# PSUM bank and SBUF tag assignment for the routing, attention and block-0 filler paths

A Trainium2 kernel in Tile, reviewed for correctness before it was run.

## The reference

~~~python
import jax, jax.numpy as jnp
from jax import lax
import numpy as np
D_MODEL = 1024
BATCH = 1
SEQ = 512
DEPTH = 2
EPS = 1e-6
GLA_HEADS = 4
GLA_DK = 128
GLA_DV = 256
GLA_GATE_RANK = 16
GLA_GATE_TAU = 16.0
GLA_CHUNK = 64
GLA_PROJ = GLA_HEADS * (2 * GLA_DK + 2 * GLA_DV) + GLA_GATE_RANK
SWA_HEADS = 16
SWA_KV_HEADS = 4
SWA_GROUP = SWA_HEADS // SWA_KV_HEADS
SWA_HEAD_DIM = 64
SWA_WINDOW = 128
SWA_BLOCK = 128
ROT_DIM = SWA_HEAD_DIM // 4
ROPE_THETA = 500000.0
PEER_HEADS = 8
PEER_N_KEYS = 128
PEER_EXPERTS = PEER_N_KEYS * PEER_N_KEYS
PEER_TOPK = 16
PEER_QDIM = 256
PEER_BLOCK = 128
kernel_name = "yoco_gla_swa_sink_peer_block"
def rmsnorm(x, g):
    x32 = x.astype(jnp.float32)
    y = x32 * lax.rsqrt(jnp.mean(x32 * x32, axis=-1, keepdims=True) + EPS)
    return (y * g.astype(jnp.float32)).astype(x.dtype)
def modulate(x, g, shift, scale):
    return rmsnorm(x, g) * (1.0 + scale[:, None, :]) + shift[:, None, :]
def rope_tables(positions):
    inv = ROPE_THETA ** (-jnp.arange(0, ROT_DIM, 2, dtype=jnp.float32) / ROT_DIM)
    ang = positions.astype(jnp.float32)[..., None] * inv
    return jnp.cos(ang), jnp.sin(ang)
def apply_partial_rope(x, cos, sin):
    half = ROT_DIM // 2
    xr = x[..., :ROT_DIM].astype(jnp.float32)
    x1, x2 = xr[..., :half], xr[..., half:]
    c = cos[:, :, None, :]
    s = sin[:, :, None, :]
    rot = jnp.concatenate([x1 * c - x2 * s, x2 * c + x1 * s], axis=-1).astype(x.dtype)
    return jnp.concatenate([rot, x[..., ROT_DIM:]], axis=-1)
def gla_mixer(h, w_in, w_g2, b_g2, norm_g, w_out):
    bsz, s_len, _ = h.shape
    H, dk, dv, C = GLA_HEADS, GLA_DK, GLA_DV, GLA_CHUNK
    n_c = s_len // C
    proj = h @ w_in
    q, k, v, og, gl = jnp.split(proj, [H * dk, 2 * H * dk, 2 * H * dk + H * dv, 2 * H * dk + 2 * H * dv], axis=-1)
    log_a = jax.nn.log_sigmoid((gl @ w_g2 + b_g2).astype(jnp.float32)) / GLA_GATE_TAU
    shp = (bsz, n_c, C, H, dk)
    q = q.reshape(shp).astype(jnp.float32) * (dk ** -0.5)
    k = k.reshape(shp).astype(jnp.float32)
    v = v.reshape(bsz, n_c, C, H, dv).astype(jnp.float32)
    b = jnp.cumsum(log_a.reshape(shp), axis=2)
    b_last = b[:, :, -1:]
    q_t = q * jnp.exp(b)
    k_t = k * jnp.exp(-b)
    k_dec = k * jnp.exp(b_last - b)
    scores = jnp.einsum('bnchd,bnmhd->bnhcm', q_t, k_t)
    tri = jnp.tril(jnp.ones((C, C), dtype=bool))
    scores = jnp.where(tri, scores, 0.0)
    o_intra = jnp.einsum('bnhcm,bnmhe->bnche', scores, v)
    dec = jnp.exp(b_last[:, :, 0])
    def step(state, inp):
        q_n, k_n, v_n, d_n = inp
        o_n = jnp.einsum('bchd,bhde->bche', q_n, state)
        state = d_n[..., None] * state + jnp.einsum('bchd,bche->bhde', k_n, v_n)
        return state, o_n
    xs = (jnp.moveaxis(q_t, 1, 0), jnp.moveaxis(k_dec, 1, 0), jnp.moveaxis(v, 1, 0), jnp.moveaxis(dec, 1, 0))
    _, o_inter = lax.scan(step, jnp.zeros((bsz, H, dk, dv), jnp.float32), xs)
    o = (o_intra + jnp.moveaxis(o_inter, 0, 1)).reshape(bsz, s_len, H, dv)
    o = rmsnorm(o, norm_g) * jax.nn.silu(og.reshape(bsz, s_len, H, dv).astype(jnp.float32))
    return (o.reshape(bsz, s_len, H * dv) @ w_out).astype(h.dtype)
def shared_kv(h, kv_w, cos, sin):
    bsz, s_len, _ = h.shape
    kv = h @ kv_w
    k, v = jnp.split(kv, 2, axis=-1)
    k = apply_partial_rope(k.reshape(bsz, s_len, SWA_KV_HEADS, SWA_HEAD_DIM), cos, sin)
    v = v.reshape(bsz, s_len, SWA_KV_HEADS, SWA_HEAD_DIM)
    return k, v
def swa_sink_attention(h, w_q, sinks, w_out, k, v, cos, sin):
    bsz, s_len, _ = h.shape
    P = SWA_BLOCK
    n_b = s_len // P
    q = apply_partial_rope((h @ w_q).reshape(bsz, s_len, SWA_HEADS, SWA_HEAD_DIM), cos, sin)
    q = q.reshape(bsz, n_b, P, SWA_KV_HEADS, SWA_GROUP, SWA_HEAD_DIM)
    def band(t):
        prev = jnp.pad(t, ((0, 0), (P, 0), (0, 0), (0, 0)))[:, :s_len]
        shp = (bsz, n_b, P, SWA_KV_HEADS, SWA_HEAD_DIM)
        return jnp.concatenate([prev.reshape(shp), t.reshape(shp)], axis=2)
    k_band, v_band = band(k), band(v)
    s = jnp.einsum('bnqkgd,bnmkd->bnkgqm', q, k_band).astype(jnp.float32) * (SWA_HEAD_DIM ** -0.5)
    qi = jnp.arange(P)[:, None]
    mi = jnp.arange(2 * P)[None, :]
    rel = qi + P - mi
    in_window = (rel >= 0) & (rel < SWA_WINDOW)
    key_pos = jnp.arange(n_b)[:, None, None] * P - P + mi[None]
    mask = in_window[None] & (key_pos >= 0)
    s = jnp.where(mask[None, :, None, None], s, -jnp.inf)
    sink = sinks.astype(jnp.float32).reshape(SWA_KV_HEADS, SWA_GROUP)[None, None, :, :, None, None]
    m = jnp.maximum(jnp.max(s, axis=-1, keepdims=True), sink)
    p = jnp.exp(s - m)
    probs = p / (jnp.sum(p, axis=-1, keepdims=True) + jnp.exp(sink - m))
    o = jnp.einsum('bnkgqm,bnmkd->bnqkgd', probs, v_band.astype(jnp.float32))
    return (o.reshape(bsz, s_len, SWA_HEADS * SWA_HEAD_DIM) @ w_out).astype(h.dtype)
def peer(h, w_q, subkeys, u_tab, v_tab):
    bsz, s_len, d = h.shape
    half = PEER_QDIM // 2
    tokens = h.reshape(-1, PEER_BLOCK, d)
    def block(xb):
        q = (xb @ w_q).reshape(PEER_BLOCK, PEER_HEADS, PEER_QDIM)
        s1 = jnp.einsum('phd,nd->phn', q[..., :half], subkeys[0])
        s2 = jnp.einsum('phd,nd->phn', q[..., half:], subkeys[1])
        v1, i1 = lax.top_k(s1, PEER_TOPK)
        v2, i2 = lax.top_k(s2, PEER_TOPK)
        cand = (v1[..., :, None] + v2[..., None, :]).reshape(PEER_BLOCK, PEER_HEADS, PEER_TOPK * PEER_TOPK)
        cs, ci = lax.top_k(cand, PEER_TOPK)
        e = (jnp.take_along_axis(i1, ci // PEER_TOPK, axis=-1) * PEER_N_KEYS
             + jnp.take_along_axis(i2, ci % PEER_TOPK, axis=-1))
        g = jax.nn.softmax(cs.astype(jnp.float32), axis=-1)
        u = u_tab[e]
        a = jax.nn.gelu(jnp.einsum('pd,phkd->phk', xb, u).astype(jnp.float32), approximate=False)
        return jnp.einsum('phk,phkd->pd', g * a, v_tab[e].astype(jnp.float32)).astype(xb.dtype)
    return lax.map(block, tokens).reshape(bsz, s_len, d)
def setup_inputs(seed: int = 0) -> dict:
    key = jax.random.key(seed)
    ks = jax.random.split(key, 24)
    n_a = DEPTH // 2
    n_b = DEPTH - n_a
    D = D_MODEL
    f32 = jnp.float32
    def nrm(k, shape, scale):
        return jax.random.normal(k, shape, f32) * scale
    positions = (jax.random.randint(ks[2], (BATCH, 1), 0, 4096, dtype=jnp.int32)
                 + jnp.arange(SEQ, dtype=jnp.int32)[None, :])
    return {
        "x": nrm(ks[0], (BATCH, SEQ, D), 1.0),
        "c": nrm(ks[1], (BATCH, D), 1.0),
        "positions": positions,
        "mod_w": nrm(ks[3], (DEPTH, D, 6 * D), 0.5 * D ** -0.5),
        "mod_b": nrm(ks[4], (DEPTH, 6 * D), 0.02),
        "norm_g": 1.0 + nrm(ks[5], (DEPTH, 2, D), 0.02),
        "gla_w_in": nrm(ks[6], (n_a, D, GLA_PROJ), D ** -0.5),
        "gla_w_g2": nrm(ks[7], (n_a, GLA_GATE_RANK, GLA_HEADS * GLA_DK), GLA_GATE_RANK ** -0.5),
        "gla_b_g2": nrm(ks[8], (n_a, GLA_HEADS * GLA_DK), 0.1),
        "gla_norm_g": 1.0 + nrm(ks[9], (n_a, GLA_DV), 0.02),
        "gla_w_out": nrm(ks[10], (n_a, GLA_HEADS * GLA_DV, D), (GLA_HEADS * GLA_DV) ** -0.5),
        "kv_mod_w": nrm(ks[11], (D, 2 * D), 0.5 * D ** -0.5),
        "kv_mod_b": nrm(ks[12], (2 * D,), 0.02),
        "kv_norm_g": 1.0 + nrm(ks[13], (D,), 0.02),
        "kv_w": nrm(ks[14], (D, 2 * SWA_KV_HEADS * SWA_HEAD_DIM), D ** -0.5),
        "swa_w_q": nrm(ks[15], (n_b, D, SWA_HEADS * SWA_HEAD_DIM), D ** -0.5),
        "swa_sinks": nrm(ks[16], (n_b, SWA_HEADS), 0.5),
        "swa_w_out": nrm(ks[17], (n_b, SWA_HEADS * SWA_HEAD_DIM, D), (SWA_HEADS * SWA_HEAD_DIM) ** -0.5),
        "peer_w_q": nrm(ks[18], (DEPTH, D, PEER_HEADS * PEER_QDIM), D ** -0.5),
        "peer_subkeys": nrm(ks[19], (DEPTH, 2, PEER_N_KEYS, PEER_QDIM // 2), (PEER_QDIM // 2) ** -0.5),
        "peer_u": nrm(ks[20], (DEPTH, PEER_EXPERTS, D), D ** -0.5),
        "peer_v": nrm(ks[21], (DEPTH, PEER_EXPERTS, D), PEER_HEADS ** -0.5),
        "final_norm_g": 1.0 + nrm(ks[22], (D,), 0.02),
    }
def reference(x, c, positions, mod_w, mod_b, norm_g, gla_w_in, gla_w_g2, gla_b_g2, gla_norm_g,
              gla_w_out, kv_mod_w, kv_mod_b, kv_norm_g, kv_w, swa_w_q, swa_sinks, swa_w_out,
              peer_w_q, peer_subkeys, peer_u, peer_v, final_norm_g):
    n_a = DEPTH // 2
    cos, sin = rope_tables(positions)
    c_act = jax.nn.silu(c)
    k_sh, v_sh = None, None
    for l in range(DEPTH):
        mod = c_act @ mod_w[l] + mod_b[l]
        sh1, sc1, g1, sh2, sc2, g2 = jnp.split(mod, 6, axis=-1)
        h = modulate(x, norm_g[l, 0], sh1, sc1)
        if l < n_a:
            y = gla_mixer(h, gla_w_in[l], gla_w_g2[l], gla_b_g2[l], gla_norm_g[l], gla_w_out[l])
        else:
            j = l - n_a
            y = swa_sink_attention(h, swa_w_q[j], swa_sinks[j], swa_w_out[j], k_sh, v_sh, cos, sin)
        x = x + (g1[:, None, :] * y).astype(x.dtype)
        h = modulate(x, norm_g[l, 1], sh2, sc2)
        y = peer(h, peer_w_q[l], peer_subkeys[l], peer_u[l], peer_v[l])
        x = x + (g2[:, None, :] * y).astype(x.dtype)
        if l == n_a - 1:
            kv_mod = c_act @ kv_mod_w + kv_mod_b
            kv_shift, kv_scale = jnp.split(kv_mod, 2, axis=-1)
            k_sh, v_sh = shared_kv(modulate(x, kv_norm_g, kv_shift, kv_scale), kv_w, cos, sin)
    return rmsnorm(x, final_norm_g)
_drawn_inputs = setup_inputs
def setup_inputs(seed=0):
    import zlib
    import numpy as np
    out = dict(_drawn_inputs(seed))
    spreads = {}
    factors = {'norm_g': 3.698,
     'gla_b_g2': 4.578,
     'gla_norm_g': 7.888,
     'kv_mod_b': 8.0,
     'kv_norm_g': 8.0,
     'swa_sinks': 64.0,
     'final_norm_g': 8.078}
    for name, (base, spread) in spreads.items():
        noise = np.random.default_rng([zlib.crc32(name.encode()), seed]).standard_normal(out[name].shape)
        drawn = base * np.exp(spread * noise) if base else spread * noise
        out[name] = __import__('jax').numpy.asarray(drawn.astype(out[name].dtype))
    for name, factor in factors.items():
        out[name] = (out[name] * factor).astype(out[name].dtype)
    return out
~~~

## The kernel before

This version deadlocked:

~~~text
DeadlockException: Deadlock detected!
Tile w_17799 (needed by I-17800, InstDMACopy from kernel.py::97) is waiting for a slot of tag 'gw' of pool 'gb' (bufs=4); all of that tag's slots are held by w_17772, w_17774, w_17776, w_17778.
Tile ps_tr_17698 (needed by I-17699, InstMatmult from kernel.py::713) is waiting for a slot of tag 'pm' of pool 'psa' (bufs=1); all of that tag's slots are held by ps_tr_17692.
Tile pT_17691 (needed by I-17697, InstTensorCopy from kernel.py::714) is waiting for a slot of tag 'gC' of pool 'gf' (bufs=1); all of that tag's slots are held by Qg_17603.
If the tiles on a line above must be live at the same time, raise bufs= for their tag or give some of them another tag.
  line 977, in kernel: with tile.TileContext(nc) as tc:
~~~

Parts that the change does not touch are left out, as marked.

~~~python
import math
from contextlib import ExitStack, contextmanager
import concourse.bass as bass
import concourse.tile as tile
from concourse import mybir
from concourse.bass import ds, ts
from concourse.masks import make_identity
from concourse._compat import with_exitstack
F32 = mybir.dt.float32
F32R = mybir.dt.float32r
F16 = mybir.dt.float16
I32 = mybir.dt.int32
U32 = mybir.dt.uint32
AF = mybir.ActivationFunctionType
ALU = mybir.AluOpType
AX = mybir.AxisListType
PSUM = bass.MemoryType.PSUM
P = 128
D = 1024
KT = 8
S = 512
NB = 4
EPS = 1e-6
HG = 4
DV = 256
CH = 64
NH = 8
NK = 128
TOPK = 16
NE = NK * NK
ROWS = [16, 8, 5, 4, 3, 2, 2, 2] + [1] * 8
NCAND = sum(ROWS)
STARTS = [sum(ROWS[:a]) for a in range(16)]
TD = 384
NBD = 3
TG = 16
OB = 2
NA = 16
GSC = 2.0 ** 14
PACE = [[1.0] * 16 + [2.25] * 16 + [2.9] * 64 + [3.5] * 32, [1.0] * 16 + [2.0] * 16 + [2.3] * 64 + [2.7] * 32]
@with_exitstack
def kernel_body(ctx, tc, x, c_col, pos, mod_w, mod_b, norm_g, w_in, w_gl, w_g2, b_g2, gla_ng, gla_wo,
# ... lines 43 to 45 left out
    const = ctx.enter_context(tc.tile_pool(name="const", bufs=1))
    mid = ctx.enter_context(tc.tile_pool(name="mid", bufs=1))
    dram = ctx.enter_context(tc.tile_pool(name="dram", bufs=1, space=bass.MemoryType.DRAM))
    psa = ctx.enter_context(tc.tile_pool(name="psa", bufs=1, space=PSUM))
# ... lines 50 to 61 left out
    def cload(ap, shape, name, dt=F32):
        t = const.tile(shape, dt, tag=name, name=name)
        nc.sync.dma_start(t, ap)
        return t
    ident = const.tile([P, P], F32, tag="ident", name="ident")
    make_identity(nc, ident)
    ones1 = const.tile([P, 1], F32, tag="ones1", name="ones1")
    nc.vector.memset(ones1, 1.0)
    epsb = const.tile([P, 1], F32, tag="epsb", name="epsb")
    nc.vector.memset(epsb, EPS)
    starts = const.tile([P, 16, TOPK], F16, tag="starts", name="starts")
    for j in range(16):
        nc.gpsimd.memset(starts[:, j, :], float(STARTS[j]))
    iob = const.tile([P, NK, TG], F16, tag="iob", name="iob")
    nc.gpsimd.iota(iob, [[1, NK], [0, TG]], base=0, channel_multiplier=0, allow_small_or_imprecise_dtypes=True)
    c_sb = cload(c_col, [P, KT], "c_sb")
    cs = const.tile([P, KT], F32, tag="cs", name="cs")
# ... lines 79 to 83 left out
    grow = [dram.tile([1, D], F32, name=f"grow{l}", tag=f"grow{l}") for l in range(2)]
    xs = [dram.tile([P, D], F32, name=f"xs{b}", tag=f"xs{b}") for b in range(NB)]
    def ps_tile(env, kind):
        pool, tag, bufs = env.psum[kind]
        if not isinstance(tag, str):
            pool, tag, bufs = tag[env.turn % len(tag)]
            env.turn += 1
        return pool.tile([P, 512], F32, tag=tag, name=f"ps_{kind}", bufs=bufs)
    def stream_w(env, ap):
        pool, tag, n, bufs = env.w
        r = []
        for kt in range(0, KT, n):
            t = pool.tile([P, n, 512], F32, tag=tag, name="w", bufs=bufs)
# ... lines 97 to 99 left out
    def gemv(env, w_ap, ch0, nchunk, b_sb, r):
        for ch in range(ch0, ch0 + nchunk):
            acc = env.tmp.tile([P, 512], F32, tag=env.t2k, name="gacc", bufs=2)
# ... lines 103 to 106 left out
            with tc.high_priority():
                col = ps_tile(env, "tr")
                for q in range(4):
                    nc.tensor.matmul(col[:, q:q + 1], acc[:, ts(q, P)], ones1, start=True, stop=True)
                nc.vector.tensor_tensor(r[:, ts(ch, 4)], col[:, 0:4], b_sb[:, ts(ch, 4)], op=ALU.add)
    def mod_scale(sc, g, name):
        a = const.tile([P, KT], F32, tag=name, name=name)
        nc.vector.scalar_tensor_tensor(a, sc, 1.0, g, op0=ALU.add, op1=ALU.mult)
        return a
    def rstd_of(env, src, n, scr):
        ss = env.small.tile([P, 1], F32, tag="ss", name="ss")
        nc.scalar.activation(scr, src, AF.Square, accum_out=ss)
        sd = env.small.tile([P, 1], F32, tag="sd", name="sd")
        nc.scalar.activation(sd, ss, AF.Sqrt, bias=epsb, scale=1.0 / n)
        r = env.small.tile([P, 1], F32, tag="rs", name="rs")
        nc.vector.reciprocal(r, sd)
        return r
    def modulate_T(env, X, *mods):
        xn = env.big.tile([P, D], F32, tag=env.xn, name="xn")
        r = rstd_of(env, X, D, xn)
        nc.vector.tensor_scalar_mul(xn, X, r)
        for half in range(2):
            pt = ps_tile(env, "tr")
            for q in range(4):
                nc.tensor.transpose(pt[:, ts(q, P)], xn[:, ts(half * 4 + q, P)], ident)
            for m, (A, B, hT) in enumerate(mods):
                for q in range(4):
# ... lines 134 to 140 left out
    def transpose8(env, src, dst):
        for half in range(2):
            pt = ps_tile(env, "tr")
            for q in range(4):
                nc.tensor.transpose(pt[:, ts(q, P)], src[:, ts(half * 4 + q, P)], ident)
            nc.scalar.copy(dst[:, ts(half, 4), :], pt.rearrange("p (k t) -> p k t", t=P))
    def bcast_half(env, col, half, dst):
        pt = ps_tile(env, "tr")
        for q in range(4):
            kt = half * 4 + q
            nc.tensor.matmul(pt[:, ts(q, P)], col[:, kt:kt + 1].to_broadcast([P, P]), ident, start=True, stop=True)
        nc.scalar.copy(dst, pt)
    def gated_add(env, X, half, y, gate):
        t = env.tmp.tile([P, 512], F32, tag=env.t2k, name="ga")
        nc.vector.tensor_tensor(t, y, gate, op=ALU.mult)
        nc.vector.tensor_tensor(X[:, ts(half, 512)], X[:, ts(half, 512)], t, op=ALU.add)
    def rope_tables():
        p_sb = cload(pos, [P, NB], "p_sb", I32)
        pf = const.tile([P, NB], F32, tag="pf", name="pf")
        nc.vector.tensor_copy(pf, p_sb)
        inv = const.tile([P, KT], F32, tag="inv", name="inv")
# ... lines 162 to 164 left out
        ang = const.tile([P, NB, 8], F32, tag="ang", name="ang")
# ... lines 166 to 176 left out
        k = const.tile([P, NB, 8], F32, tag="kk", name="kk")
# ... lines 178 to 182 left out
        t = const.tile([P, NB, 8], F32, tag="angt", name="angt")
        nc.vector.tensor_scalar(t, ang, -lim, lim, op0=ALU.max, op1=ALU.min)
        sn = const.tile([P, NB, 8], F32, tag="sn", name="sn")
        nc.scalar.activation(sn, t, AF.Sin)
        c2 = const.tile([P, NB, 8], F32, tag="c2", name="c2")
# ... lines 188 to 190 left out
        co = const.tile([P, NB, 8], F32, tag="co", name="co")
        nc.scalar.activation(co, c2, AF.Sin)
        return co, sn
    def rope(env, t, nh, b):
# ... lines 195 to 198 left out
        r = [env.small.tile([P, nh, 8], F32, tag=f"rope{i}", name=f"rope{i}", bufs=1) for i in range(4)]
# ... lines 200 to 206 left out
    def split_w(env, ap):
        pool, n, bufs = env.w3
        for kt in range(0, KT, n):
            t = pool.tile([P, n, 512], F32, tag="w3", name="w3", bufs=bufs)
            nc.sync.dma_start(t, ap[kt // 4, :, kt % 4:kt % 4 + n, :])
            H = pool.tile([P, n, 512], F32R, tag="w3H", name="w3H", bufs=bufs)
            L = pool.tile([P, n, 512], F32R, tag="w3L", name="w3L", bufs=bufs)
# ... lines 214 to 223 left out
    def gla(mod, mod_first, mod_more, finish):
        left = ExitStack()
        gq = left.enter_context(tc.tile_pool(name="gq", bufs=1, reuse_waits="tile"))
        def mm_tile():
            return ps_tile(env, "mm")
        qt = gq.tile([P, HG, S], F32, name="qt")
        kt_ = gq.tile([P, HG, S], F32, name="kt_")
        kd = gq.tile([P, NB, HG, P], F32, name="kd")
        dec = gq.tile([P, HG, S // CH], F32, name="dec")
        V = gq.tile([P, NB, D], F32, name="V")
        SG = gq.tile([P, NB, D], F32, name="SG")
        mask = gq.tile([P, P], U32, name="mask")
        st = gq.tile([P, HG, DV], F32, name="st")
        scT = [gq.tile([P, P], F32, tag=f"scT{i}", name="scT") for i in range(2)]
        ng = gq.tile([P, 2], F32, name="ng")
# ... lines 239 to 242 left out
        with tc.tile_pool(name="gla", bufs=1, reuse_waits="tile") as gp1, \
                tc.tile_pool(name="glaps", bufs=1, space=PSUM, reuse_waits="tile") as gps:
            env = Env()
            env.psum = {"tr": (gps, "tr", 2), "mm": (gps, "mm", 4)}
            env.small, env.big, env.xn = gp1, gp1, "xn"
            env.w3 = (gp1, 2, 2)
            hHg = gp1.tile([P, KT, S], F32R, tag="hHg", name="hHg")
            hLg = gp1.tile([P, KT, S], F32R, tag="hLg", name="hLg")
            xT = V.rearrange("p b d -> p (b d)").rearrange("p (k t) -> p k t", t=S)
            for b in range(NB):
                xt = gp1.tile([P, D], F32, tag="xt", name="xt", bufs=2)
                nc.sync.dma_start(xt, x[ts(b, P), :])
                xn = gp1.tile([P, D], F32, tag="xn", name="xn")
                r = rstd_of(env, xt, D, xn)
                nc.vector.tensor_scalar_mul(xn, xt, r)
                for half in range(2):
                    pt = ps_tile(env, "tr")
                    for q in range(4):
                        nc.tensor.transpose(pt[:, ts(q, P)], xn[:, ts(half * 4 + q, P)], ident)
                    nc.scalar.copy(xT[:, ts(half, 4), ts(b, P)], pt.rearrange("p (k t) -> p k t", t=P))
            A, B = mod_first()
# ... lines 264 to 267 left out
            wgl = gp1.tile([P, KT, 16], F32, name="wgl")
            nc.sync.dma_start(wgl, w_gl)
            wglH = gp1.tile([P, KT, 16], F32R, name="wglH")
            wglL = gp1.tile([P, KT, 16], F32R, name="wglL")
            split_rows(wgl, wglH, wglL)
            wg2 = gp1.tile([16, 512], F32, name="wg2")
            nc.sync.dma_start(wg2, w_g2)
            bg2 = gp1.tile([P, HG], F32, name="bg2")
            nc.sync.dma_start(bg2, b_g2)
            seg = gp1.tile([P, S], F32, name="seg")
            nc.vector.memset(seg, 1.0)
            nc.vector.memset(seg.rearrange("p (c t) -> p c t", t=CH)[:, :, 0:1], 0.0)
            maskf = gp1.tile([P, P], F32, name="maskf")
# ... lines 281 to 287 left out
            glT = gp1.tile([16, S], F32, name="glT")
            nc.scalar.copy(glT, pg[:16, :])
            for ci, dst in ((0, qt), (1, kt_)):
                pqs = [mm_tile() for _ in range(HG)]
                for kt, wh, wl in split_w(env, w_in[ci]):
# ... lines 293 to 299 left out
            Z, AZ = (SG[:, 2 * e:2 * e + 2, :].rearrange("p b d -> p (b d)").rearrange("p (h t) -> p h t", t=S)
                     for e in range(2))
            for h in range(HG):
                pl = ps_tile(env, "tr")
                nc.tensor.matmul(pl, wg2[:, ts(h, P)], glT, start=True, stop=True)
                nc.scalar.activation(Z[:, h, :], pl, AF.Identity, bias=bg2[:, h:h + 1])
# ... lines 306 to 308 left out
            for h in range(HG):
# ... lines 310 to 312 left out
                bT = gp1.tile([P, S], F32, name="bT")
                nc.vector.tensor_tensor_scan(bT, seg, z, 0.0, op0=ALU.mult, op1=ALU.add)
                b3 = bT.rearrange("p (c t) -> p c t", t=CH)
                nc.scalar.activation(az, bT, AF.Exp)
                nc.vector.tensor_tensor(qt[:, h, :], qt[:, h, :], az, op=ALU.mult)
                nc.vector.tensor_copy(dec[:, h, :], az.rearrange("p (c t) -> p c t", t=CH)[:, :, CH - 1])
                dl = gp1.tile([P, S], F32, name="dl")
                nc.vector.tensor_tensor(dl.rearrange("p (c t) -> p c t", t=CH),
                                        b3[:, :, CH - 1:CH].to_broadcast([P, S // CH, CH]), b3, op=ALU.subtract)
                nc.scalar.activation(dl, dl, AF.Exp)
                nc.vector.tensor_tensor(dl, kt_[:, h, :], dl, op=ALU.mult)
                nc.scalar.activation(bT, bT, AF.Exp, scale=-1.0)
                nc.vector.tensor_tensor(kt_[:, h, :], kt_[:, h, :], bT, op=ALU.mult)
                pt = ps_tile(env, "tr")
                for b in range(NB):
                    nc.tensor.transpose(pt[:, ts(b, P)], dl[:, ts(b, P)], ident)
                nc.scalar.copy(kd[:, :, h, :], pt.rearrange("p (b t) -> p b t", b=NB))
            for ch in range(2, 6):
                pvs = [mm_tile() for _ in range(NB)]
                for kt, wh, wl in split_w(env, w_in[ch]):
                    for b in range(NB):
                        mm3k(pvs[b], kt, hHg[:, kt, ts(b, P)], hLg[:, kt, ts(b, P)], wh, wl)
                for b, pv in enumerate(pvs):
                    if ch < 4:
                        nc.scalar.copy(V[:, b, ts(ch - 2, 512)], pv)
                    else:
                        nc.scalar.activation(SG[:, b, ts(ch - 4, 512)], pv, AF.Silu)
            mod_more()
        with tc.tile_pool(name="gla2", bufs=1, reuse_waits="tile") as g2, \
                tc.tile_pool(name="glaps2", bufs=1, space=PSUM, reuse_waits="tile") as gps:
            env = Env()
            env.psum = {"tr": (gps, "tr", 1), "mm": (gps, "mm", 2)}
            env.rpsum = {"mm": (gps, "rA", 1), "sc": (gps, "rA", 1), "tr": (gps, "rT", 1)}
            env.tmp, env.t2k, env.small, env.big, env.xn = g2, "t2k", g2, g2, "O"
            env.w = (g2, "wo", 2, 3)
            gate = g2.tile([P, D], F32, tag="gate", name="gate")
            for half in range(2):
                bcast_half(env, mod[:, 16:24], half, gate[:, ts(half, 512)])
            for b in range(NB):
                O = g2.tile([P, D], F32, name="O")
                for h in range(HG):
                    po = gps.tile([P, DV], F32, tag="po", name="po")
                    psc = mm_tile()
                    nc.tensor.matmul(psc[:, :P], kt_[:, h, ts(b, P)], qt[:, h, ts(b, P)], start=True, stop=True)
                    sc = scT[h % 2]
                    nc.vector.copy_predicated(sc, mask, psc[:, :P])
                    for i in range(2):
                        lo = b * P + i * CH
                        hs = slice(i * CH, (i + 1) * CH)
                        nc.tensor.matmul(po[hs, :], sc[hs, hs], V[hs, b, ts(h, DV)], start=True, stop=False)
                        nc.tensor.matmul(po[hs, :], qt[:, h, lo:lo + CH], st[:, h, :], start=False, stop=True)
                        pss = mm_tile()
                        nc.tensor.matmul(pss[:, :DV], kd[hs, b, h, :], V[hs, b, ts(h, DV)], start=True, stop=True)
                        nc.vector.scalar_tensor_tensor(st[:, h, :], st[:, h, :], dec[:, h, 2 * b + i:2 * b + i + 1],
                                                       pss[:, :DV], op0=ALU.mult, op1=ALU.add)
                    scr = g2.tile([P, DV], F32, name="scr")
                    r = rstd_of(env, po, DV, scr)
                    nc.vector.scalar_tensor_tensor(O[:, ts(h, DV)], po, r, SG[:, b, ts(h, DV)], op0=ALU.mult,
                                                   op1=ALU.mult)
                oT = g2.tile([P, KT, P], F32, name="oT")
                for half in range(2):
                    pt = ps_tile(env, "tr")
                    for q in range(4):
                        nc.tensor.transpose(pt[:, ts(q, P)], O[:, ts(half * 4 + q, P)], ident)
                    for q in range(4):
                        nc.scalar.mul(oT[:, half * 4 + q, :], pt[:, ts(q, P)], ng[:, q % 2:q % 2 + 1])
                xt = g2.tile([P, D], F32, tag="xt", name="xt2")
# ... lines 380 to 388 left out
    def topk16(pool, sets, n):
        rest = [pool.tile([P, n], F32, tag=f"s2_{n}", name="s2", bufs=len(sets)) for _ in sets]
# ... lines 391 to 400 left out
    def lookup(pool, key, codes, table, name):
        eq = pool.tile([P, 16, NH, TOPK], F16, tag="eq", name="eq")
# ... lines 403 to 409 left out
        o = pool.tile([P, NH * TOPK], F32, tag=name, name=name)
# ... lines 411 to 413 left out
    def route(pool, v16, i16):
        v4 = v16.rearrange("p (h two) k -> p h two k", two=2)
        fi = pool.tile([P, 2, TOPK, NH], F16, tag="fi", name="fi")
        nc.vector.tensor_copy(fi, i16.rearrange("p (h two) k -> p two k h", two=2))
        def table(vals):
            tab = pool.tile([P, 16, NH, TOPK], F16, tag="tab", name="tab")
# ... lines 420 to 424 left out
        cand = pool.tile([P, NH, NCAND], F32, tag="cand", name="cand")
# ... lines 426 to 433 left out
        cv = pool.tile([P, NH, TOPK], F32, tag="cv", name="cv")
        ci = pool.tile([P, NH, TOPK], U32, tag="ci", name="ci")
        for h4 in range(0, NH, 4):
            topk16(pool, [(cand[:, h, :], cv[:, h, :], ci[:, h, :]) for h in range(h4, h4 + 4)], NCAND)
        cif = pool.tile([P, NH * TOPK], F16, tag="cif", name="cif")
        nc.vector.tensor_copy(cif, ci.rearrange("p h k -> p (h k)"))
        row = pool.tile([P, NH * TOPK], F16, tag="row", name="row")
        nc.vector.tensor_scalar(row, cif, float(STARTS[1]), float(STARTS[1]), op0=ALU.is_ge, op1=ALU.mult)
        for s0, s1 in zip(STARTS[1:7], STARTS[2:8]):
            t = pool.tile([P, NH * TOPK], F16, tag="rowt", name="rowt", bufs=2)
            nc.vector.tensor_scalar(t, cif, float(s1), float(s1 - s0), op0=ALU.is_ge, op1=ALU.mult)
            nc.vector.tensor_tensor(row, row, t, op=ALU.add)
        t = pool.tile([P, NH * TOPK], F16, tag="rowt", name="rowt", bufs=2)
# ... lines 447 to 451 left out
        g = pool.tile([P, NH, TOPK], F32, tag="g", name="g")
        nc.vector.tensor_tensor(g, cv, cv[:, :, 0:1].to_broadcast([P, NH, TOPK]), op=ALU.subtract)
        nc.scalar.activation(g, g, AF.Exp)
        sm = pool.tile([P, NH], F32, tag="sm", name="sm")
        nc.vector.tensor_reduce(sm, g, AX.X, ALU.add)
        rs = pool.tile([P, NH], F32, tag="rsm", name="rsm")
# ... lines 458 to 460 left out
    def route_front(env, l, hT, rp):
        v16 = rp.tile([P, 16, TOPK], F32, tag="v16", name="v16")
        i16 = rp.tile([P, 16, TOPK], U32, tag="i16", name="i16")
        wpool, wtag, _, wbufs = env.w
        for ch in range(4):
            pq = ps_tile(env, "mm")
            for q in range(4):
                w = wpool.tile([P, KT, P], F32, tag=wtag, name="w", bufs=wbufs)
# ... lines 469 to 471 left out
            qq = env.big.tile([P, 512], F32, tag=env.qq, name="qq")
            nc.scalar.copy(qq, pq)
            psc = ps_tile(env, "sc")
            for q in range(4):
                nc.tensor.matmul(psc[:, ts(q, P)], qq[:, ts(q, P)], sk_sb[l][:, q % 2, :], start=True, stop=True)
            sc = env.tmp.tile([P, 512], F32, tag=env.t2k, name="scg", bufs=env.scb)
            nc.scalar.copy(sc, psc)
            topk16(rp, [(sc[:, ts(q, P)], v16[:, ch * 4 + q, :], i16[:, ch * 4 + q, :]) for q in range(4)], NK)
        return route(rp, v16, i16)
    def route_block(env, l, b, hT, rp):
        g, i1, i2 = route_front(env, l, hT, rp)
        sl = ts(b - 1, P)
        pt = ps_tile(env, "tr")
        for q, t in enumerate((i1, i2, g.rearrange("p h k -> p (h k)"))):
            nc.tensor.transpose(pt[:, ts(q, P)], t, ident)
        nc.scalar.copy(i1T[:, sl], pt[:, 0:P])
        nc.scalar.copy(i2T[:, sl], pt[:, P:2 * P])
        gT = rp.tile([P, P], F32, tag="gT", name="gT")
# ... lines 490 to 492 left out
    def dense(l, yps, obase):
        Y = []
        first = []
        with tc.tile_pool(name="dna", bufs=1, reuse_waits="tile") as da, \
                tc.tile_pool(name="dnb", bufs=1, reuse_waits="tile") as dp, \
                tc.tile_pool(name="dns", bufs=1, reuse_waits="tile") as ds_:
            slots = [(ds_ if i else da).tile([P, 16, TD], F32, tag=f"wg{i}", name=f"wg{i}") for i in range(4)]
# ... lines 500 to 502 left out
            def group(qt, t16):
                if qt == 0:
                    pm = yps.tile([P, 16, 32], F32, tag=f"y{t16 % 3}{t16 // 3 % 2}", name="pm0")
                else:
                    pm = psa.tile([P, 16, 32], F32, tag="pm", name="pmb")
                s16 = ts(t16, 16)
                o1s = []
                with prio(obase):
                    o2 = dp.tile([P, 32, 16], F16, tag="o2", name="o2")
                    nc.vector.tensor_tensor(o2, iob[:, ts(qt, 32), :],
                                            i2T[:, s16].unsqueeze(1).to_broadcast([P, 32, 16]), op=ALU.is_equal)
                    og = dp.tile([P, 2, 32, 16], F16, tag="og", name="og", bufs=OB)
                    nc.vector.tensor_tensor(og, o2.unsqueeze(1).to_broadcast([P, 2, 32, 16]),
                                            ghl[:, :, s16].unsqueeze(2).to_broadcast([P, 2, 32, 16]), op=ALU.mult)
                    o1 = dp.tile([P, NK, 16], F16, tag="o1", name="o1", bufs=OB)
                    nc.vector.tensor_tensor(o1, iob, i1T[:, s16].unsqueeze(1).to_broadcast([P, NK, 16]),
                                            op=ALU.is_equal)
                for t in range(16):
                    nc.tensor.matmul(pm[:, t, :], o1[:, :, t], og[:, 0, :, t], start=True, stop=False)
                    nc.tensor.matmul(pm[:, t, :], o1[:, :, t], og[:, 1, :, t], start=False, stop=True)
                for e in range(2):
                    nc.scalar.mul(slot(2 * qt + e)[:, :, ts(t16, 16)],
                                  pm[:, :, ts(e, 16)].rearrange("p t i -> p i t"), 1.0 / GSC)
            def halves(own):
                if own:
                    return [da.tile([P, KT, P], F32R, tag=t, name=t) for t in ("UH", "UL")]
                return [dp.tile([P, D], F32R, tag=t, name=t).rearrange("p (k t) -> p k t", t=P) for t in ("VH", "VL")]
            def act(i, out):
                u = da.tile([P, KT, P], F32, tag="uv", name="u", bufs=3)
                nc.sync.dma_start(u, u_t[l, i])
                UH, UL = halves(True)
                split_rows(u, UH, UL)
                pa = psa.tile([P, 512], F32, tag="pa", name="pa")
                mm3(pa[:, :TD], [(UH[:, kt, :], UL[:, kt, :], hH[:, kt, :], hL[:, kt, :]) for kt in range(KT)])
                nc.scalar.activation(out, pa[:, :TD], AF.Gelu)
            def stage1(i):
                g = dp.tile([P, TD], F32, tag="g", name="g")
# ... lines 540 to 544 left out
                v = da.tile([P, D], F32, tag="uv", name="v", bufs=3)
                nc.sync.dma_start(v, v_t[l, i])
                VH, VL = (t.rearrange("p k t -> p (k t)") for t in halves(i < NA and i % 2))
                split_rows(v, VH, VL)
                first.append(nc.vector.tensor_tensor(g, src, slot(i // 16)[:, i % 16, :], op=ALU.mult))
                WH = dp.tile([P, TD], F32R, tag="WH", name="WH", bufs=2)
                WL = dp.tile([P, TD], F32R, tag="WL", name="WL", bufs=2)
# ... lines 552 to 564 left out
            Y += [[yps.tile([P, 512], F32, tag=f"y{b}{h}", name="Y") for h in range(2)] for b in range(NBD)]
# ... lines 566 to 580 left out
    def dense_end(fp, Y, gcol, X):
        gate = fp.tile([P, D], F32, tag="gate", name="gate")
        env = Env()
        env.psum = {"tr": (psa, "pa", 1)}
        env.tmp, env.t2k = fp, "t2k"
        for h in range(2):
# ... lines 587 to 591 left out
    def gather_front(env, rp, l, X, hT, gcol, A, B):
        modulate_T(env, X, (A, B, hT))
        ht = mid.tile([P, D], F32, tag="gY", name="htg")
        transpose8(env, hT.rearrange("p k t -> p (k t)"), ht.rearrange("p (k t) -> p k t", t=P))
        for h in range(2):
            gt = env.tmp.tile([P, 512], F32, tag=env.t2k, name="gt")
# ... lines 598 to 600 left out
    def gather_sel(env, l, hT, rp):
# ... lines 602 to 605 left out
        ei = mid.tile([P, NH * TOPK], I32, tag="ei", name="ei")
        nc.vector.tensor_copy(ei, i2)
        gk = mid.tile([P, NH * TOPK], F32, tag="gk", name="gk")
        nc.vector.tensor_copy(gk, g.rearrange("p h k -> p (h k)"))
        return ei, gk
    def gather_back(l, at, ht, ei, gk):
# ... lines 612 to 616 left out
        def row(name):
            return gb.tile([P, D], F32, tag="gw", name=name, bufs=4)
# ... lines 619 to 630 left out
        y = mid.tile([P, D], F32, tag="gY", name="yg")
# ... lines 632 to 640 left out
        X = row("gx")
# ... lines 642 to 646 left out
        else:
            fg, o = row("gfg"), row("gfo")
            nc.sync.dma_start(fg, fin_g.partition_broadcast(P))
            genv.small = gb
            r = rstd_of(genv, y, D, o)
            nc.vector.scalar_tensor_tensor(o, y, r, fg, op0=ALU.mult, op1=ALU.mult)
            nc.sync.dma_start(out[ts(0, P), :], o)
    def final(env, X, b):
        fg = env.big.tile([P, D], F32, tag=env.fg, name="fg", bufs=env.fgb)
        nc.sync.dma_start(fg, fin_g.partition_broadcast(P))
        o = env.big.tile([P, D], F32, tag=env.xn, name="fo")
# ... lines 658 to 660 left out
    def kv_finish(env, b, pk, KT_out, V_out):
        kk = env.tmp.tile([P, 512], F32, tag=env.t2k, name="kk")
        nc.scalar.copy(kk[:, :256], pk[:, :256])
        nc.scalar.copy(V_out, pk[:, 256:])
        rope(env, kk[:, :256], 4, b)
        pt = ps_tile(env, "tr")
        for i in range(2):
            nc.tensor.transpose(pt[:, ts(i, P)], kk[:, ts(i, P)], ident)
        nc.scalar.copy(KT_out, pt[:, :256].rearrange("p (i t) -> p i t", i=2))
    def swa_core(env, b, kp, Q, kv, oT):
        mts = [b - 1, b] if b else [b]
        W = len(mts) * P
        lo = 2 * P - W
        qT = env.big.tile([P, 4, P], F32, tag=env.qt, name="qTs", bufs=env.qtb)
        pt = ps_tile(env, "tr")
        for q in range(4):
            nc.tensor.transpose(pt[:, ts(q, P)], Q[:, ts(q, P)], ident)
        nc.scalar.copy(qT, pt.rearrange("p (k t) -> p k t", t=P))
        SC = env.big.tile([P, 4, 2, W], F32, tag=env.sc, name="SC", bufs=env.scs)
# ... lines 680 to 693 left out
        mx = env.small.tile([P, 8], F32, tag="mx", name="mx", bufs=env.scs)
        nc.vector.tensor_reduce(mx, S8, AX.X, ALU.max)
        nc.vector.tensor_tensor(mx, mx, sk8, op=ALU.max)
        es = env.small.tile([P, 8], F32, tag="es", name="es", bufs=env.scs)
        nc.vector.tensor_tensor(es, sk8, mx, op=ALU.subtract)
        nc.scalar.activation(es, es, AF.Exp)
        nm = env.small.tile([P, 8], F32, tag="nm", name="nm", bufs=env.scs)
        nc.vector.tensor_scalar_mul(nm, mx, -1.0)
        den = env.small.tile([P, 8], F32, tag="den", name="den", bufs=env.scs)
# ... lines 703 to 707 left out
        pT = env.big.tile([P, 2, len(mts), 512], F32, tag=env.pT, name="pT", bufs=env.scs)
        for i in range(2):
            for mi in range(len(mts)):
                pt = ps_tile(env, "tr")
                for j in range(4):
                    nc.tensor.transpose(pt[:, ts(j, P)], SC[:, j, i, ts(mi, P)], ident)
                nc.scalar.copy(pT[:, i, mi, :], pt)
        po = ps_tile(env, "po")
        for i in range(2):
            for mi, mt in enumerate(mts):
                nc.tensor.matmul(po[ts(i, 64), :], kv(mt)[1][:, ts(kp * 2 + i, 64)], pT[:, i, mi, :],
                                 start=mi == 0, stop=mi == len(mts) - 1)
        nc.scalar.copy(oT[:, ts(kp, 4), :], po.rearrange("p (k t) -> p k t", t=P))
    def g_attn(gp, mod, Ak, Bk, A, B):
        env = genv
        X0 = gp.tile([P, D], F32, tag="gX", name="X0")
        nc.sync.dma_start(X0, xs[0])
        hT = gp.tile([P, KT, P], F32, tag="gB", name="hTk")
        hTq = gp.tile([P, KT, P], F32, tag="gD", name="hTq")
        modulate_T(env, X0, (Ak, Bk, hT), (A, B, hTq))
        w = stream_w(env, kv_w)
        pk = ps_tile(env, "mm")
        for kt in range(KT):
            nc.tensor.matmul(pk, hT[:, kt, :], w(kt), start=kt == 0, stop=kt == KT - 1)
        kv_finish(env, 0, pk, K0, V0)
        Q = gp.tile([P, D], F32, tag="gC", name="Qg")
        for ch in range(2):
            w = stream_w(env, swa_wq[ch])
            pq = ps_tile(env, "mm")
            for kt in range(KT):
                nc.tensor.matmul(pq, hTq[:, kt, :], w(kt), start=kt == 0, stop=kt == KT - 1)
            nc.scalar.copy(Q[:, ts(ch, 512)], pq)
        rope(env, Q, 16, 0)
        oT = gp.tile([P, KT, P], F32, tag="gD", name="oTg")
        for kp in range(2):
            swa_core(env, 0, kp, Q[:, ts(kp, 512)], lambda mt: (K0, V0), oT)
        for ch in range(2):
            gt = gp.tile([P, 512], F32, tag="gate", name="gt1")
            bcast_half(env, mod[:, 16:24], ch, gt)
            w = stream_w(env, swa_wo[ch])
            py = ps_tile(env, "mm")
            for kt in range(KT):
                nc.tensor.matmul(py, oT[:, kt, :], w(kt), start=kt == 0, stop=kt == KT - 1)
            gated_add(env, X0, ch, py, gt)
        nc.sync.dma_start(xs[0], X0)
        return X0
    def peer_h(env, b, X, A, B, hT):
        modulate_T(env, X, (A, B, hT))
        split_rows(hT, hH[:, :, ts(b - 1, P)], hL[:, :, ts(b - 1, P)])
        return hT
    def swa_d(mod, Ak, Bk, A, B, A4, B4, XD, rbase):
        with tc.tile_pool(name="sd", bufs=1, reuse_waits="tile") as sp, \
                tc.tile_pool(name="sr", bufs=1, side="right", reuse_waits="tile") as sr, \
                tc.tile_pool(name="sdps", bufs=1, space=PSUM, reuse_waits="tile") as sps:
            env = Env()
            env.psum = {"mm": (sps, "mm", 3), "po": (sps, "rA", 1),
                        "tr": (None, ((sps, "tr", 1), (sps, "rT", 1)), None),
                        "pp": (None, ((psa, "pa", 1), (psa, "pm", 1)), None)}
            env.tmp, env.t2k, env.small, env.big = sp, "t2k", sp, sp
            env.xn, env.qt, env.sc, env.pT, env.qtb, env.scs = "xn", "qT", "SC", "pT", 3, 2
            env.w = (sp, "w", 2, 3)
            renv = Env()
            renv.psum = {"mm": (sps, "rA", 1), "sc": (sps, "rT", 1), "tr": (sps, "rT", 1)}
            renv.tmp, renv.t2k, renv.big, renv.qq, renv.scb = sr, "rsc", sr, "qq", 2
            renv.w = (sr, "w", 2, 3)
            KD = [sp.tile([P, 2, P], F32, tag=f"KD{b}", name="KD") for b in range(NBD)]
            VD = [sp.tile([P, 256], F32, tag=f"VD{b}", name="VD") for b in range(NBD)]
            def kv(mt):
                return (K0, V0) if mt == 0 else (KD[mt - 1], VD[mt - 1])
            def h4k(name):
                return sp.tile([P, KT, P], F32, tag="h4k", name=name, bufs=6)
            def project(hTs, ap):
                w = stream_w(env, ap)
                pqs = [ps_tile(env, "mm") for _ in range(NBD)]
                for kt in range(KT):
                    for b in range(NBD):
                        nc.tensor.matmul(pqs[b], hTs[b][:, kt, :], w(kt), start=kt == 0, stop=kt == KT - 1)
                return pqs
            hk = [h4k("hTk") for _ in range(NBD)]
            hq = [h4k("hTq") for _ in range(NBD)]
            for b in range(NBD):
                modulate_T(env, XD[b], (Ak, Bk, hk[b]), (A, B, hq[b]))
            for b, pk in enumerate(project(hk, kv_w)):
                kv_finish(env, b + 1, pk, KD[b], VD[b])
            gate = sp.tile([P, D], F32, tag="gate", name="gate")
            for h in range(2):
                bcast_half(env, mod[:, 16:24], h, gate[:, ts(h, 512)])
            oT = []
            for kp in range(2):
                Q = []
                for b, pq in enumerate(project(hq, swa_wq[kp])):
                    Q.append(sp.tile([P, 512], F32, tag="Q", name="Q", bufs=3))
                    nc.scalar.copy(Q[b], pq)
                    rope(env, Q[b], 8, b + 1)
                for b in range(NBD):
                    if kp == 0:
                        oT.append(h4k("oTs"))
                    swa_core(env, b + 1, kp, Q[b], kv, oT[b])
            for b in range(1, NB):
                for ch in range(2):
                    w = stream_w(env, swa_wo[ch])
                    py = ps_tile(env, "mm")
                    for kt in range(KT):
                        nc.tensor.matmul(py, oT[b - 1][:, kt, :], w(kt), start=kt == 0, stop=kt == KT - 1)
                    gated_add(env, XD[b - 1], ch, py, gate[:, ts(ch, 512)])
                nc.sync.dma_start(xs[b], XD[b - 1])
                hT = h4k("hTd")
                peer_h(env, b, XD[b - 1], A4, B4, hT)
                with prio(rbase):
                    route_block(renv, 1, b, hT, sr)
    co, sn = rope_tables()
    snk = const.tile([P, 16], F32, tag="snk", name="snk")
    nc.sync.dma_start(snk, sinks.partition_broadcast(P))
    msk = const.tile([P, 2 * P], F32, tag="msk", name="msk")
    nc.gpsimd.memset(msk, 0.0)
    nc.gpsimd.affine_select(out=msk[:, 0:P], in_=msk[:, 0:P], compare_op=ALU.is_gt, fill=-1.0e30, base=0,
                            pattern=[[1, P]], channel_multiplier=-1)
    nc.gpsimd.affine_select(out=msk[:, P:], in_=msk[:, P:], compare_op=ALU.is_ge, fill=-1.0e30, base=0,
                            pattern=[[-1, P]], channel_multiplier=1)
    m0 = const.tile([P, 48], F32, tag="m0", name="m0")
    m1 = const.tile([P, 48], F32, tag="m1", name="m1")
    mk = const.tile([P, 16], F32, tag="mk", name="mk")
    i1T = mid.tile([P, TD], F16, tag="i1T", name="i1T")
    i2T = mid.tile([P, TD], F16, tag="i2T", name="i2T")
    ghl = mid.tile([P, 2, TD], F16, tag="ghl", name="ghl")
    hH = mid.tile([P, KT, TD], F32R, tag="hH", name="hH")
    hL = mid.tile([P, KT, TD], F32R, tag="hL", name="hL")
    a0 = mid.tile([P, NH * TOPK], F32, tag="a0", name="a0")
    K0 = mid.tile([P, 2, P], F32, tag="K0", name="K0")
    V0 = mid.tile([P, 256], F32, tag="V0", name="V0")
    sk_sb = [cload(subk[l], [P, 2, NK], f"sk{l}") for l in range(2)]
    penv = Env()
    penv.psum = {"tr": (psa, "pa", 1)}
    pro = tc.tile_pool(name="pro", bufs=1, side="right", reuse_waits="tile")
    pp = pro.__enter__()
# ... lines 843 to 853 left out
            gemv(penv, mod_w[1], 0, 12, modb_sb[:, 1, :], m1)
            cols["Ak"] = mod_scale(mk[:, 8:16], kvng_sb, "Ak")
            cols["A3"] = mod_scale(m1[:, 8:16], ng_sb[:, 1, 0, :], "A3")
            cols["A4"] = mod_scale(m1[:, 32:40], ng_sb[:, 1, 1, :], "A4")
    gs = []
    def fin0(env, pool, b, xt):
        nc.sync.dma_start(xs[b], xt)
        hT = pool.tile([P, KT, P], F32, tag="hTd", name="hTd", bufs=2)
        renv = Env()
        renv.psum, renv.tmp, renv.t2k, renv.big, renv.qq, renv.w = env.rpsum, pool, "rsc", pool, "qq", (pool, "w", 2, 3)
        renv.scb = 4
        if b == 0:
            ht = gather_front(env, pool, 0, xt, hT, m0[:, 40:48], cols["A2"], m0[:, 24:32])
            with prio(R0):
                gs.append((ht, *gather_sel(renv, 0, hT, pool)))
        else:
            peer_h(env, b, xt, cols["A2"], m0[:, 24:32], hT)
            with prio(R0):
                route_block(renv, 0, b, hT, pool)
    R0, D0, SW, R1, D1, GG = (i * 1_000_000 for i in (1, 2, 3, 4, 5, 100))
    G1 = D0 - 500_000
    gla(m0, mod_first, mod_more, fin0)
    pro.__exit__(None, None, None)
    A2, Ak, A3, A4 = (cols[k] for k in ("A2", "Ak", "A3", "A4"))
    gb = ctx.enter_context(tc.tile_pool(name="gb", bufs=1, side="right", reuse_waits="tile"))
    genv = Env()
    genv.psum = {k: (psa, "pm", 1) for k in ("tr", "mm", "pp", "po", "sc")}
    genv.scs = 1
    genv.xn, genv.qt, genv.sc, genv.pT, genv.qq = "gA", "gB", "gA", "gC", "gA"
    genv.w, genv.qtb, genv.scb = (gb, "gw", 2, 4), 1, 1
    @contextmanager
    def g_pool():
        with tc.tile_pool(name="gf", bufs=1, side="right", reuse_waits="tile") as gf:
            genv.tmp, genv.t2k, genv.small, genv.big = gf, "t2k", gf, gf
            yield gf
    def ypool():
        return tc.tile_pool(name="dnps", bufs=1, space=PSUM, reuse_waits="tile")
    def xd_tiles(pool):
        return [pool.tile([P, D], F32, tag=f"XD{b}", name="XD") for b in range(NBD)]
    yctx = ExitStack()
    with prio(D0):
        Y, at = dense(0, yctx.enter_context(ypool()), D0 + 500_000)
    with prio(GG):
        gather_back(0, at, *gs[0])
    with prio(G1):
        with tc.tile_pool(name="fill", bufs=1, side="right", reuse_waits="tile") as fill:
            fill.tile([P, 16, TD], F32, tag="fill", name="fill")
            with g_pool() as gf:
                X0 = g_attn(gf, m1, Ak, mk[:, 0:8], A3, m1[:, 0:8])
                hT = gf.tile([P, KT, P], F32, tag="gB", name="hTg")
                ht = gather_front(genv, gf, 1, X0, hT, m1[:, 40:48], A4, m1[:, 24:32])
                gs.append((ht, *gather_sel(genv, 1, hT, gf)))
    with prio(SW), tc.tile_pool(name="xd", bufs=1, reuse_waits="tile") as xd:
        XD = xd_tiles(xd)
        with tc.tile_pool(name="fe", bufs=1, reuse_waits="tile") as fe:
            dense_end(fe, Y, m0[:, 40:48], XD)
        yctx.close()
        swa_d(m1, Ak, mk[:, 0:8], A3, m1[:, 0:8], A4, m1[:, 24:32], XD, R1)
    with prio(D1):
# ... lines 913 to 915 left out
        with tc.tile_pool(name="fe", bufs=1, reuse_waits="tile") as fe:
            XD = xd_tiles(fe)
            dense_end(fe, Y, m1[:, 40:48], XD)
            env = Env()
            env.small, env.big, env.xn, env.fg, env.fgb = fe, fe, "fo", "fg", 1
            for b in range(NBD):
                final(env, XD[b], b + 1)
# ... lines 923 to 967 left out
def kernel(**inputs):
# ... lines 969 to 972 left out
    for name, a in layouts(inputs).items():
        arrays[f"in_{name}"] = a
        args.append(nc.dram_tensor(f"in_{name}", a.shape, mybir.dt.from_np(a.dtype), kind="ExternalInput").ap())
    args.append(nc.dram_tensor("out_0", (S, D), F32, kind="ExternalOutput").ap())
# ... lines 977 to 981 left out
~~~

## The change

The edit gives the block-0 filler attention a buffer plan in which the transposed probabilities share a slot with the transposed queries instead of with Q, which both head-pair passes need. It also spreads the routing path over three PSUM banks: projections in `rA`, key scores in `rT`, and the final index and gate transposes in the shared `pm` bank. After the last attention core of the three-block path, that path's transposes stay on their own `tr` bank, so the low-priority routing work no longer holds up the modulation.

~~~diff
--- before.py
+++ after.py
@@ -341,9 +341,9 @@
         with tc.tile_pool(name="gla2", bufs=1, reuse_waits="tile") as g2, \
                 tc.tile_pool(name="glaps2", bufs=1, space=PSUM, reuse_waits="tile") as gps:
             env = Env()
             env.psum = {"tr": (gps, "tr", 1), "mm": (gps, "mm", 2)}
-            env.rpsum = {"mm": (gps, "rA", 1), "sc": (gps, "rA", 1), "tr": (gps, "rT", 1)}
+            env.rpsum = {"mm": (gps, "rA", 1), "sc": (gps, "rT", 1), "tr": (psa, "pm", 1)}
             env.tmp, env.t2k, env.small, env.big, env.xn = g2, "t2k", g2, g2, "O"
             env.w = (g2, "wo", 2, 3)
             gate = g2.tile([P, D], F32, tag="gate", name="gate")
             for half in range(2):
@@ -766,9 +766,9 @@
             env.tmp, env.t2k, env.small, env.big = sp, "t2k", sp, sp
             env.xn, env.qt, env.sc, env.pT, env.qtb, env.scs = "xn", "qT", "SC", "pT", 3, 2
             env.w = (sp, "w", 2, 3)
             renv = Env()
-            renv.psum = {"mm": (sps, "rA", 1), "sc": (sps, "rT", 1), "tr": (sps, "rT", 1)}
+            renv.psum = {"mm": (sps, "rA", 1), "sc": (sps, "rT", 1), "tr": (psa, "pm", 1)}
             renv.tmp, renv.t2k, renv.big, renv.qq, renv.scb = sr, "rsc", sr, "qq", 2
             renv.w = (sr, "w", 2, 3)
             KD = [sp.tile([P, 2, P], F32, tag=f"KD{b}", name="KD") for b in range(NBD)]
             VD = [sp.tile([P, 256], F32, tag=f"VD{b}", name="VD") for b in range(NBD)]
@@ -802,8 +802,9 @@
                 for b in range(NBD):
                     if kp == 0:
                         oT.append(h4k("oTs"))
                     swa_core(env, b + 1, kp, Q[b], kv, oT[b])
+            env.psum["tr"] = (sps, "tr", 1)
             for b in range(1, NB):
                 for ch in range(2):
                     w = stream_w(env, swa_wo[ch])
                     py = ps_tile(env, "mm")
@@ -878,9 +879,9 @@
     gb = ctx.enter_context(tc.tile_pool(name="gb", bufs=1, side="right", reuse_waits="tile"))
     genv = Env()
     genv.psum = {k: (psa, "pm", 1) for k in ("tr", "mm", "pp", "po", "sc")}
     genv.scs = 1
-    genv.xn, genv.qt, genv.sc, genv.pT, genv.qq = "gA", "gB", "gA", "gC", "gA"
+    genv.xn, genv.qt, genv.sc, genv.pT, genv.qq = "gA", "gB", "gA", "gB", "gA"
     genv.w, genv.qtb, genv.scb = (gb, "gw", 2, 4), 1, 1
     @contextmanager
     def g_pool():
         with tc.tile_pool(name="gf", bufs=1, side="right", reuse_waits="tile") as gf:
~~~

## The check

The check is the build for the chip, then a run in the instruction-level simulator with its race detector on. The run must end, and the outputs must be finite and agree with the reference within bounds. The ways it can end:

A. it passes
B. a data race: two accesses to the same memory (SBUF, PSUM or DRAM) that nothing orders, a PSUM bank conflict among them
C. a semaphore race: a wait that different increments can meet, or an increment or clear that is not ordered with a wait and can change what the wait sees
D. deadlock or hang: instructions wait on each other for ever, whether the build finds the cycle, the simulator stops, or the run times out
E. NaN or inf turns up in an output or on the way
F. wrong values: finite, but they differ from the reference by more than the check allows
G. a read of memory that was never written or still holds another tile's data, or an access out of bounds
H. the build refuses the kernel: no space, an operand or instruction that the hardware rules do not allow, or a check of the builder such as low-precision accumulation
I. the chip stops the program with an error

## The review, before the run

**The reported cycle.** `Q` takes `gC` with one buffer, and both passes of `for kp in range(2)` read it. The old `pT` also asked for `gC`, so pass 0 could not write `pT` until pass 1 had read `Q`. Pass 1 needs `pm`, which queues behind pass 0's transposes. The `gw` line in the message is downstream: `swa_wo[0]` fills four slots and waits for `oT`.

**`gB` after the change.** The tenants in code order are `hTk`, `qT` and `pT` for pass 0, `qT` and `pT` for pass 1, then `hTg`.
- `hTk` is last read by the `kv_w` matmuls, before `Q` is built.
- `qT` feeds the score matmuls in the omitted lines. `pT` is first written from transposes of the finished `SC`, which depends on all of those scores.
- Pass 0's `pT` ends at the `po` matmuls. Pass 1's `qT` copy needs only that.
- `hTg` comes after pass 1's `po`.

One buffer is enough. With `b=0`, `pT` is 2·1·512 = 1024 floats, equal to `hTk`, so the slot does not grow.

**Other filler tags.** `gA` holds `xn`, `SC`, `SC`, `xn`, then `qq` four times, all disjoint. `gD` holds `hTq`, then `oT`, whose first write follows both Q projections. `gX` holds only `X0`. `t2k` holds `kk`, `ga`, `gt` and `scg` in turn. `gw` has four buffers against four tiles per `stream_w`.

**`psa`/`pm`.** Code order is now: three `route_block` transposes in `gla2`, `pmb` of dense layer 0, the filler's tiles, `pp` of `swa_d`, three `route_block` transposes, then `pmb` of dense layer 1.
- The new tenant lives from `nc.tensor.transpose(pt[:, ts(q, P)], t, ident)` to the copies into `i1T`, `i2T` and the gate split. None of that needs another `pm` tile.
- `gla2` has no other user of `pm`, since `penv` uses `pa`.
- In `swa_d` every `swa_core` precedes every `route_block`, and the later blocks use `mm` and `tr`.

**`rA` and `rT`.** In `swa_d`, `po` and the alternating `tr` tiles come first, then routing's `mm` and `sc`. `pq` is copied to `qq` before `psc` is needed. In `gla2` each tag now has one kind of tenant.

**`env.psum["tr"] = (sps, "tr", 1)`.** The tag is a string, so `ps_tile` skips the alternation. The only remaining `tr` user is `modulate_T`, which drains one half before starting the next.

**Bank count.** The Trainium skill's PSUM page gives eight banks per partition. `psa` has 2. `glaps2` has tr 1 + mm 2 + po 1 + rA 1 + rT 1 = 6. `sdps` has mm 3 + rA 1 + tr 1 + rT 1 = 6. Both total 8, unchanged, and no tag was added.

**Code after the old stop.** `h4k` has six buffers: 3 `hk` + 3 `hq`, then 3 `oT` on dead `hk`, then 3 `hTd` on dead `hq`. `Q` has 3, and in code order the second pass writes after the first cores. `stream_w` with four tiles over three slots is safe, because the first tile's matmuls do not need the fourth. `htg`, `ei` and `gk` of layer 1 follow the last reads in `gather_back(0)`.

**Values and ordering.** No operand, flag, shape or arithmetic changes. The score and transpose tiles keep shape [P, 512] F32. Tile tracks the reuse of `i1T`, `i2T` and `ghl` between layers, and `xs[0]` is a tracked DRAM tile.

**Least trusted.** The right-hand SBUF stack deserves the least trust. `fill` is allocated and never written, and `sr` is later laid over the space of `fill` and `gf` under `reuse_waits="tile"`. If an unwritten tile hid an earlier tenant, `sr`'s weight loads could run early. The change does not touch this, but the failed build never reached simulation. The omitted lines of `gather_back` are the second doubt: its last branch needs `gfg` and `gfo` together, within four slots unless three more rows stay live.

Chances: A 66, B 5, C 1, D 15, E 1, F 5, G 3, H 3, I 1.

Forecast: A

## The result

The version passed the check.

## Why

**The cycle in the earlier version.** In code order, `Q = gp.tile([P, D], F32, tag="gC", name="Qg")` comes first. Each of the two `swa_core` passes then transposes half of it. `pT` took the same one-buffer tag through `genv.pT`.

The message names `Qg` as holder of `gC` and `pT_17691` as waiter. Pass 0's `pT` is the next `gC` tile after `Q`, so the waiter is in pass 0. `Q` cannot be released before pass 1 transposes its second half. Those transposes need a `pm` tile that comes later in code order. The holder of `pm`, `ps_tr_17692`, is read by the copy that writes `pT`, so it cannot be released either. That closes the loop. Reading the `gw` line as a consequence is an inference: the weight tiles named there have higher numbers than `pT_17691`.

**Why `gB` is safe.** Every tenant of `gB` ends before the next needs its first write.
- `hTk` is last read by the `kv_w` matmuls, before `Q` is built.
- `qT` is read by the score step. `pT` is written from transposes of `SC`, which exist only when the scores do. The score lines themselves are left out.
- Pass 0's `pT` ends at the `po` matmuls. Pass 1's `qT` waits for those, and they wait for nothing from pass 1.

The size does not grow: `pT` for block 0 has 2·1·512 = 1024 floats, as `hTk` has.

**Slips that would break it (not run).**
- `gA` for `pT` would rebuild the same shape of cycle. `SC` holds `gA` until all its transposes are done. The second transpose tile needs `pm`, which is held until the first is copied into `pT`, and `pT` would be waiting for `SC`.
- `gD` would let pass 0 through and stop pass 1. `oT` holds `gD` from the end of pass 0 until the output projection, and that projection needs pass 1.

**The moved PSUM tiles.** `"tr": (psa, "pm", 1)` adds three tenants to `pm` in each layer, each released by copies into SBUF. In `swa_d` all `swa_core` calls stand before the first `route_block` in code, so any `pp` tiles of the cores precede the new tenants on `pm`. The score tile on `rT` follows `nc.scalar.copy(qq, pq)`, so `pq` on `rA` does not have to outlive it.

`env.psum["tr"] = (sps, "tr", 1)` stands after the last core. `modulate_T` then needs one bank at a time and no longer shares `rT` with routing. Putting `modulate_T` back on the alternating pair would probably make it wait for routing rather than lock. That is a reading of the code, not run.

**Bank count.** Two `psa` banks plus six in `glaps2` or `sdps` make eight. Only existing tags were used.

**What is not settled.** All the edits ran together, so no run shows which of the PSUM edits the kernel needed. The message names no `rA` or `rT` tile. The passing run covers the kernel as a whole, the left-out lines included, but gives no reason for any one of them.

## On a chip

The pass leaves open a run on the chip and its timing, since no hardware run is shown. The Trainium skill's PSUM page says that a collision on one bank and quadrant can return wrong data or drop writes, as a rule with an error status, and that the hardware does not arbitrate. In this kernel Tile's ordering of the bank accesses has to prevent that. Whether moving the routing transposes to `pm` gains any time is shown by nothing.

## The review in hindsight

The forecast was right. The deciding step was listing the tenants of `gB` in code order and finding that each one's last read depends on nothing later: "Pass 0's `pT` ends at the `po` matmuls. Pass 1's `qT` copy needs only that." The same listing for `pm`, with the remark that every `swa_core` precedes every `route_block`, closed a second place where a new cycle could have formed.

The doubt over `fill` and the right-hand SBUF stack was fair to state, because the failed build had never reached simulation. The pass with the race detector on settles it for the simulator. The doubt over four `gw` rows in `gather_back` rested on left-out lines, and the build found no deadlock there.

The review did not test the other tags that `pT` might have taken. Trying `gA` and `gD` would have shown why `gB` fits and how little room there was.

## What to carry to other kernels

When a buffer is moved to another one-slot tag, list all tenants of that tag in code order, and check that each tenant's last read needs neither the next tenant's first write nor anything that waits on that write, through data or through a slot of another tag. A tile read by several passes of a loop should not share a single slot with a tile that each pass first writes, unless its later reads are shown to need nothing that waits on that write. Follow the PSUM bank along with the SBUF tag: the deadlock here needed both `gC` and `pm` to close.
